# A change to a kernel

A Trainium2 kernel in raw Bass. Each change is traced through the code before it is run; then its result is given, and at the end why.

## The inputs

From the reference program:

~~~python
D_MODEL = 1024
BATCH = 1
SEQ = 2048
DEPTH = 1
MEM_LEN = 256
N_MIXERS = 2
CHUNK = 64
NORM_EPS = 1e-6
GLA_HEADS = 4
GLA_DK = (D_MODEL // 2) // GLA_HEADS
GLA_DV = D_MODEL // GLA_HEADS
GLA_GATE_RANK = 16
GLA_TAU = 16.0
HGRN_EXPAND = 128
HGRN_HEADS = D_MODEL // HGRN_EXPAND
HGRN_DF = HGRN_EXPAND
HGRN_FDIM = HGRN_HEADS * HGRN_DF
HGRN_DI = D_MODEL // HGRN_HEADS
XA_HEADS = 4
XA_DH = 128
XA_DIM = XA_HEADS * XA_DH
MLP_HIDDEN = 4 * D_MODEL
MIX_OUT_DIM = D_MODEL + XA_DIM
GLA_SPLITS = (GLA_HEADS * GLA_DK, GLA_HEADS * GLA_DK, GLA_HEADS * GLA_DV, GLA_GATE_RANK, D_MODEL, XA_DIM)
HGRN_SPLITS = (HGRN_FDIM, HGRN_FDIM, D_MODEL, D_MODEL, XA_DIM)
GLA_IN_DIM = sum(GLA_SPLITS)
HGRN_IN_DIM = sum(HGRN_SPLITS)
kernel_name = "hybrid_gla_hgrn2_memxattn_sqrelu"
_drawn_inputs = setup_inputs
def setup_inputs(seed: int = 0) -> dict:
    key = jax.random.key(seed)
    ks = jax.random.split(key, 20)
    n_gla = len(range(0, DEPTH, N_MIXERS))
    n_hgrn = len(range(1, DEPTH, N_MIXERS))
    f32 = jnp.float32
    def w(k, shape, fan_in):
        return jax.random.normal(k, shape, f32) * (fan_in ** -0.5)
    def gain(k, shape):
        return 1.0 + 0.02 * jax.random.normal(k, shape, f32)
    return {
        "x": jax.random.normal(ks[0], (BATCH, SEQ, D_MODEL), f32),
        "mem": jax.random.normal(ks[1], (BATCH, MEM_LEN, D_MODEL), f32),
        "norm_mix": gain(ks[2], (DEPTH, D_MODEL)),
        "norm_mem": gain(ks[3], (DEPTH, D_MODEL)),
        "w_kv": w(ks[4], (DEPTH, D_MODEL, 2 * XA_DIM), D_MODEL),
        "w_out": w(ks[5], (DEPTH, MIX_OUT_DIM, D_MODEL), MIX_OUT_DIM),
        "norm_mlp": gain(ks[6], (DEPTH, D_MODEL)),
        "w_up": w(ks[7], (DEPTH, D_MODEL, MLP_HIDDEN), D_MODEL),
        "w_down": w(ks[8], (DEPTH, MLP_HIDDEN, D_MODEL), MLP_HIDDEN),
        "gla_w_in": w(ks[9], (n_gla, D_MODEL, GLA_IN_DIM), D_MODEL),
        "gla_w_gate2": w(ks[10], (n_gla, GLA_GATE_RANK, GLA_HEADS * GLA_DK), GLA_GATE_RANK),
        "gla_b_gate": 0.1 * jax.random.normal(ks[11], (n_gla, GLA_HEADS * GLA_DK), f32),
        "gla_out_gain": gain(ks[12], (n_gla, GLA_DV)),
        "hgrn_w_in": w(ks[13], (n_hgrn, D_MODEL, HGRN_IN_DIM), D_MODEL),
        "hgrn_lower_bounds": 0.1 * jax.random.normal(ks[14], (DEPTH, HGRN_FDIM), f32),
        "hgrn_out_gain": gain(ks[15], (n_hgrn, HGRN_DI)),
        "final_norm": gain(ks[16], (D_MODEL,)),
    }
def setup_inputs(seed=0):
    import zlib
    import numpy as np
    out = dict(_drawn_inputs(seed))
    spreads = {}
    factors = {'norm_mix': 2.81,
     'norm_mem': 8.0,
     'norm_mlp': 9.997,
     'gla_out_gain': 18.874,
     'final_norm': 8.103}
    for name, (base, spread) in spreads.items():
        noise = np.random.default_rng([zlib.crc32(name.encode()), seed]).standard_normal(out[name].shape)
        drawn = base * np.exp(spread * noise) if base else spread * noise
        out[name] = __import__('jax').numpy.asarray(drawn.astype(out[name].dtype))
    for name, factor in factors.items():
        out[name] = (out[name] * factor).astype(out[name].dtype)
    return out
~~~

## The kernel

This version passes the check below. Parts that the changes do not touch are left out, as marked.

~~~python
from contextlib import ExitStack
import numpy as np
import concourse.bass as bass
from concourse import mybir
F32 = mybir.dt.float32
F32R = mybir.dt.float32r
BF16 = mybir.dt.bfloat16
U8 = mybir.dt.uint8
ALU = mybir.AluOpType
ACT = mybir.ActivationFunctionType
AX_X = mybir.AxisListType.X
P = 128
D = 1024
KD = D // P
# ... lines 15 to 28 left out
HIDDEN = 4 * D
# ... lines 30 to 50 left out
FCOLS = CHUNK // KD
KG = 4
# ... lines 53 to 58 left out
OPERANDS = 7
A11, A12, A22, S1, S2, S3, S4 = range(OPERANDS)
B11, B21, B22, T1, T3, T4, T2 = range(7)
PRODUCTS = [("M1", A11, B11, (0, 0)), ("M5", S1, T1, (1, 1)), ("M6", S2, T2, (0, 1)), ("M3", S4, B22, (0, 1)),
            ("M7", S3, T3, (1, 1)), ("M2", A12, B21, (0, 0)), ("M4", A22, T4, (1, 0))]
OPERANDS_OF = {name: (a, b, quarter) for name, a, b, quarter in PRODUCTS}
BEGIN = ("M1", "M2", "M5")
SUMS = (S1, S2, S3, S4)
OUT_PIECES = [[("M1", "m", 0)], [("M5", "m", 0)], [("M1", "y", 0), ("M1", "y", 2)], [("M2", "m", 0), ("M2", "y", 0)],
              [("M2", "y", 2), ("M5", "y", 0)], [("M5", "y", 2), ("M6", "m", 0)], [("M6", "y", 0), ("M6", "y", 2)],
              [("M3", "m", 0), ("M3", "y", 0)], [("M3", "y", 2), ("M7", "m", 0)], [("M7", "y", 0), ("M7", "y", 2)],
              [("M4", "m", 0), ("M4", "y", 0)], [("M4", "y", 2)]]
OUT_BANKS = {"M1": 2, "M6": 2, "M7": 2, "M4": 2, "M5": 4, "M3": 4, "M2": 6}
ORDERED = {"M2": "M1", "M3": "M6", "M7": "M5"}
Y_PLACE = {S4: 0, S3: 1, S1: 2, S2: 3}
MEM_PLACE = {S1: 0, S2: 1, S3: 2, S4: 3}
Y_LOWS = [(0, 0), (1, 0), (0, 1), (1, 1), (2, 1), (3, 1)]
UPS = HIDDEN // FCOLS
MLPS = BLOCKS // 2
FIRST_UPS = 3
UP_ORDER = ("M1", "M2", "M6", "M5", "M7", "M3", "M4")
SPLIT_ORDER = ("M1", "M2", "M5", "M6", "M7", "M3", "M4")
UP_STEPS = [(c, name) for c in range(FIRST_UPS) for name in ("M1", "M2")]
UP_STEPS += [(c, name) for name in ("M5", "M6") for c in (2, 1, 0)]
UP_STEPS += [(c, name) for c in (2, 1, 0) for name in ("M7", "M3", "M4")]
UP_SPLITS = UP_STEPS + [(c, name) for c in range(FIRST_UPS, UPS) for name in SPLIT_ORDER]
UP_STEPS += [(c, name) for c in range(FIRST_UPS, UPS) for name in UP_ORDER]
UP_AT = {step: at for at, step in enumerate(UP_SPLITS)}
UP_DONE = [c for c, name in UP_STEPS if name == "M4"]
PART = CHUNK // KG
# ... lines 89 to 98 stand in the diff
DOWN_BANKS = {"M1": 0, "M6": 0, "M7": 0, "M4": 0, "M5": 4, "M3": 4, "M2": 4}
SQUARES_AT = {6 + t: (2, t) for t in range(TILES)}
SQUARES_AT.update({13 + t: (3, t) for t in range(TILES)})
ROWS_STEPS = {16: 2, 19: 3}
NEXT_H_AT = {20: (0, 1), 21: (2, 3), 22: (4, 5), 23: (6, 7)}
# ... lines 104 to 110 stand in the diff
STEPS = 2 * (C_OUT - C_V)
V_ORDER = ("M1", "M2", "M6", "M5", "M7", "M3", "M4")
V_CHUNKS = len(V_ORDER)
V_QUARTERS = (0, 4, 7, 11, 14, 18, 21, 25, 28)
V_BANKS = {"M1": 2, "M6": 2, "M7": 2, "M4": 2, "M2": 4, "M5": 4, "M3": 4}
V_KEPT = {"M2": "M1", "M3": "M6", "M7": "M5"}
V_ROWS = {(0, 0): "M2", (0, 1): "M3", (1, 0): "M4", (1, 1): "M7"}
# ... lines 118 to 120 left out
class Signal:
    def __init__(self, sem, before, per_phase, step=1):
        self.sem, self.before, self.step = sem, before, step
        self.per_phase = per_phase if isinstance(per_phase, list) else [per_phase] * BLOCKS
    def at(self, n, k):
        return self.sem, (self.before + sum(self.per_phase[:n]) + k + 1) * self.step
# ... lines 127 to 182 left out
        for pair in range(2):
# ... lines 184 to 206 left out
def output_uses(n):
# ... lines 208 to 214 left out
    yield from products("M1")
    yield from transposed((0, 0), (1, 0))
    yield from products("M5")
# ... lines 218 to 221 left out
    yield from products("M2")
    if not is_last(n):
        yield from state_uses("su", 3)
    yield from products("M6", "M3", "M7", "M4")
# ... lines 226 to 236 left out
def state_uses(what, c):
# ... lines 238 to 240 left out
    elif what == "su":
        for p in range(2):
            yield (p if last else 3 - p), ("su", c, p)
    elif what == "o":
# ... lines 245 to 248 left out
def up_bank(c, name):
    if name == "M2":
        return 3 if c == FIRST_UPS - 1 else 6 + c % 2
# ... lines 252 to 273 left out
EARLY = UseOrder(early_uses())
USES = []
# ... lines 276 to 312 left out
def build(nc, x, mem, norm_mix, norm_mem, w_kv, w_out, norm_mlp, w_up, w_down, w_in, w_gate2, b_gate,
          out_gain, final_norm, rung_masks, identity, scan_mask, x_columns, mem_columns, w_mix, w_out_mix, w_in_hi, w_in_lo,
          w_v_hi, w_v_lo, u_kept, h_kept, x_kept, out):
    with ExitStack() as ctx:
# ... lines 317 to 569 left out
        s_hi_ready = Signal(sem("s_hi_ready"), 0, len(S_ORDER))
        s_lo_ready = Signal(sem("s_lo_ready"), 0, len(S_LOW_ORDER))
        up_loaded = [Signal(sem(f"up_loaded{s}"), 0, sum(up_slot(c) == s for c in range(UPS)), 16) for s in range(3)]
        up_hi = Signal(sem("up_hi"), 0, len(UP_STEPS))
        up_lo = Signal(sem("up_lo"), 0, len(UP_STEPS))
        up_sum_ready = Signal(sem("up_sum_ready"), 0, len(UP_SUMS))
        relu_ready = Signal(sem("relu_ready"), 0, UPS)
        square_ready = Signal(sem("square_ready"), 0, UPS)
        u_sums_ready = Signal(sem("u_sums_ready"), 0, UPS)
        u_stored = Signal(sem("u_stored"), 0, UPS, 16)
        u_sums_stored = Signal(sem("u_sums_stored"), 0, UPS, 16)
# ... lines 581 to 590 left out
        def bank_count(phase, name, more):
            bank, index = USES[phase].place[name]
            ahead = sum(USES[before].count[bank] for before in range(phase))
# ... lines 594 to 612 left out
        def early_full(name):
            bank, index = EARLY.place[name]
            return bank_full[bank], index + 1
        def early_empty(name):
            bank, index = EARLY.place[name]
            return bank_read[bank], index
        def early_read(name):
            bank, index = EARLY.place[name]
# ... lines 621 to 707 left out
        def _(sp):
# ... lines 709 to 801 left out
            def half_mix_load(j):
                place, c, half = j % MIX_PLACES, j // 2, slice(j % 2 * 256, (j % 2 + 1) * 256)
                if j < 2:
                    sp.wait_ge(*up_hi.at(0, UP_AT[2, "M4"]))
                    sp.wait_ge(*up_lo.at(0, UP_AT[2, "M4"]))
# ... lines 807 to 844 left out
            def load_mixers(n):
                for i in range(1, layout(n).end):
# ... lines 847 to 854 left out
                    elif i < layout(n).out:
# ... lines 856 to 891 left out
            def load_up(m, c):
# ... lines 893 to 896 left out
                elif c == 2:
                    for pair in range(2):
                        sp.wait_ge(*full(2 * m + 1, ("out", "M7", pair)))
                else:
                    sp.wait_ge(*up_hi.at(m, UP_AT[up_ahead(c), "M4"]))
                    sp.wait_ge(*up_lo.at(m, UP_AT[up_ahead(c), "M4"]))
# ... lines 903 to 905 left out
            def store_u(m, c):
                sp.wait_ge(*square_ready.at(m, UP_DONE.index(c)))
                sp.dma_start(u_kept[:, 0:3, c, :], u[:, 0:3, :]).then_inc(u_stored.sem, 16)
            def store_u_sums(m, c):
                sp.wait_ge(*u_sums_ready.at(m, UP_DONE.index(c)))
                sp.dma_start(u_kept[:, 3:OPERANDS, c, :], u[:, 3:OPERANDS, :]).then_inc(u_sums_stored.sem, 16)
            def load_down(m, s):
                name, quarter = DOWN_STEPS[s]
                operand, slot = OPERANDS_OF[name][0], down_slot(s)
                if s < 2:
                    sp.wait_ge(*up_hi.at(m, UP_AT[UPS - 2 + s, "M4"]))
                    sp.wait_ge(*up_lo.at(m, UP_AT[UPS - 2 + s, "M4"]))
# ... lines 918 to 921 left out
                stored = u_stored if operand < S1 else u_sums_stored
                sp.wait_ge(*stored.at(m, UP_DONE.index(DEPTH * quarter + DEPTH - 1)))
                if s == 0 and m:
                    sp.wait_ge(*up_hi.at(m, UP_AT[2, "M4"]))
                    sp.wait_ge(*up_lo.at(m, UP_AT[2, "M4"]))
                elif s == 0:
                    for place in range(MIX_PLACES):
                        sp.wait_ge(half_mix_stored[place], 32 * mix_place_uses(place))
                elif s == 1:
                    sp.wait_ge(*mlp_full(m, ("up", UPS - 1, "M5")))
# ... lines 932 to 936 left out
            def load_rows(m, b):
                sp.wait_ge(*rows_stored.at(2 * m + b, 0))
                if b:
                    for name in ("M6", "M3"):
                        sp.wait_ge(*mlp_full(m, ("up", UPS - 1, name)))
                else:
                    sp.wait_ge(*u_stored.at(m, UPS - 1))
                    sp.wait_ge(*u_sums_stored.at(m, UPS - 1))
                sp.dma_start(ends[b][:], x_kept[:, b, :, :]).then_inc(rows_back[b].sem, 16)
            def load_x_rows(b):
                if b == 2:
                    for name in ("M3", "M4"):
                        sp.wait_ge(*mlp_full(0, ("up", UPS - 1, name)))
# ... lines 950 to 952 left out
            def load_mlp(m):
                load_up(m, 2)
                store_rows(2 * m + 1)
                for at in range(len(UP_STEPS)):
                    if at == UP_AT[1, "M4"] - UP_LEAD:
                        load_up(m, 3)
                    if at == UP_AT[0, "M4"] - UP_LEAD:
                        load_up(m, 4)
                    for c in range(FIRST_UPS, UPS - 2):
                        if at == UP_AT[c, "M4"] - UP_LEAD:
# ... lines 963 to 970 stand in the diff
                        half_mix_store(DOWN_MIX_AT[at - 1])
                    if at == len(UP_STEPS) - 8:
                        load_down(m, 0)
                load_down(m, 1)
                store_u(m, UPS - 1)
                store_u_sums(m, UPS - 1)
                for s in range(2, len(DOWN_STEPS)):
# ... lines 978 to 980 left out
                    if s == 4:
                        sp.wait_ge(*relu_ready.at(m, UPS - 1))
# ... lines 983 to 986 left out
                    if m < MLPS - 1 and s == 14:
                        for name in ("M1", "M7"):
                            sp.wait_ge(*mlp_full(m, ("up", UPS - 1, name)))
# ... lines 990 to 1004 left out
            for p, landed in enumerate((first_half_loaded, raw_loaded[0].sem)):
# ... lines 1006 to 1041 left out
        def _(pool):
# ... lines 1043 to 1072 left out
            def rung_products(n, c, rung):
                if rung > PAIRS:
                    pool.wait_ge(*full(n, ("rung", c, rung - 1, 1)))
                elif c:
# ... lines 1077 to 1079 left out
                for kind, (first, count, _) in enumerate(KINDS):
# ... lines 1081 to 1083 left out
            def diagonal_products(n, c):
                if c:
                    pool.wait_ge(*full(n, ("rung", c - 1, DIAGONAL, 0)))
                elif n == 0:
# ... lines 1088 to 1097 left out
            def mixers(n):
# ... lines 1099 to 1105 left out
                def y_low(c, p):
                    pool.wait_ge(*y_hi_ready.at(n, Y_LOWS.index((c, p))))
# ... lines 1108 to 1152 left out
        def _(act):
# ... lines 1154 to 1259 left out
            def mixers(n):
                enter(mixers_phase(n))
                c_end, c_out, c_r = layout(n).end, layout(n).out, layout(n).r
                def next_chunk(i):
                    if comes_split(n, i + 1):
                        return
                    if i + 1 >= c_out:
                        split_hi_out(n, i + 1)
                    else:
                        split_hi(n, i + 1)
# ... lines 1270 to 1330 left out
                def v_high(e):
                    act.wait_ge(*v_sum_ready.at(n, SUMS.index(e)))
# ... lines 1333 to 1380 left out
                for i in range(C_Q + 1, C_V):
# ... lines 1382 to 1393 left out
                    if v_by_sums(n) and i > C_Q + 1:
                        v_high((S3, S4)[i - C_K])
# ... lines 1396 to 1423 left out
                def mem_sum_high(e):
                    act.wait_ge(*mem_sum_step.at(n, {S1: 2, S2: 2, S3: 0, S4: 3}[e]))
                    nc.scalar.activation(mem_sum_hi[e], mem_sum[:, MEM_PLACE[e], :], ACT.Copy)\
                        .then_inc(mem_sum_hi_ready.sem, 1)
                def y_sum_high(e):
                    act.wait_ge(*y_sum_ready.at(n, sums_order.index(e)))
                    if e == S3:
                        act.wait_ge(*read(n, ("su", TILES - 1, 1) if state_goes_on(n, TILES - 1) else ("o", TILES - 1, 1)))
                    nc.scalar.activation(y_sum_hi[e], y_sum[:, Y_PLACE[e], :], ACT.Copy)\
                        .then_inc(y_sum_hi_ready.sem, 1)
# ... lines 1434 to 1440 left out
                for hs in range(STEPS):
# ... lines 1442 to 1446 left out
                    if v_by_sums(n) and hs >= STEPS - 2:
                        if hs == STEPS - 1:
                            next_chunk(c_out - 1)
                    elif hs % 2 == 0:
                        next_chunk(i)
# ... lines 1452 to 1455 left out
                    before = hs - 1
                    if v_by_sums(n):
                        for name in {1: ("M1",), 3: ("M6",), 5: ("M5",), 8: ("M4",)}.get(hs, ()):
                            copy_v(name)
                    elif 0 <= before < 8 and before // 2 % 2 == 1:
                        d = before // 4
                        for t in v_tiles(before):
# ... lines 1463 to 1471 left out
                    elif hs:
# ... lines 1473 to 1475 left out
                    if hs in (12, 14):
                        mem_sum_high((S1, S2)[hs // 2 - 6])
                    if n == 1 and hs in (2, 8):
                        t_high_part(2 + hs // 8)
                def even_high_part(p):
                    if p == 0:
                        act.wait_ge(*columns_back.at(n // 2, 0))
                        act.wait_ge(*full(n, ("out", "M1", 1)))
# ... lines 1484 to 1489 left out
                def next_h_high(k):
                    act.wait_ge(*columns_scaled.at(n, k))
                    if k == 0:
                        act.wait_ge(*full(n, ("out", "M1", 1)))
                    if k == KG:
                        act.wait_ge(*full(n, ("out", "M4", 1)))
                    nc.scalar.activation(h_hi[:, k, :], columns_early[:, k, :], ACT.Copy, scale=gain_mix[:, k:k + 1])\
                        .then_inc(next_high.sem, 1)
# ... lines 1498 to 1507 left out
                next_chunk(c_out)
                for c, p in Y_LOWS[:2]:
                    y_high(c, p)
                next_chunk(c_out + 1)
# ... lines 1512 to 1517 left out
                next_chunk(c_out + 2)
                mem_sum_high(S4)
                mem_sum_high(S3)
                next_chunk(c_out + 3)
                y_sum_high(S1)
                y_sum_high(S2)
# ... lines 1524 to 1537 stand in the diff
                    for p in range(2, 4):
                        even_high_part(p)
# ... lines 1540 to 1545 stand in the diff
                        up_high(n // 2, s)
# ... lines 1547 to 1554 stand in the diff
                        next_h_high(k)
                for t in range(2, TILES):
                    act.wait_ge(*read(n, ("out", "M4", t - 2)))
                    square(xres[:, t, :], "middle", n, t)
                if n % 2:
                    for s in range(2, UP_LEAD + 1):
                        up_high(n // 2, s)
                    for g in range(KD // 2):
                        last_columns(1, g)
            def up_high(m, s):
                c, name = UP_SPLITS[s]
                operand = OPERANDS_OF[name][1]
                act.wait_ge(*up_loaded[up_slot(c)].at(m, up_load(c)))
                if s < RING:
                    act.wait_ge(*weights_used.at(2 * m + 1, PIECES * (layout(2 * m + 1).end - 2) + s // 2))
                else:
                    act.wait_ge(*mlp_full(m, ("up",) + UP_SPLITS[s - RING]))
                if operand >= T1:
                    act.wait_ge(*up_sum_ready.at(m, UP_SUMS.index((c, operand))))
                nc.scalar.activation(ring_hi[:, s % RING], up_source(c, operand), ACT.Copy).then_inc(up_hi.sem, 1)
            def mlp(m):
                enter(mlp_phase(m))
                def s_high(e):
                    if e == A22:
                        for half in range(2):
                            act.wait_ge(*read(2 * m + 1, ("hT", half, KD // 2 - 1)))
                    else:
                        act.wait_ge(*s_sum_ready.at(m, S_SUM_ORDER.index((e, 1))))
                    nc.scalar.activation(up_operand[e][0], s_sum[e], ACT.Copy).then_inc(s_hi_ready.sem, 1)
                def keep_part(c, name):
                    e = {"M1": 0, "M6": 1, "M5": 2}[name]
                    if c == 2:
                        act.wait_ge(*rows_stored.at(2 * m + 1, 0))
                    elif c > 2:
                        act.wait_ge(*relu_ready.at(m, UP_DONE.index(up_ahead(c))))
# ... lines 1590 to 1612 stand in the diff
                    if s < 2:
                        for before in range(2):
                            act.wait_ge(*mlp_full(m, ("up",) + UP_SPLITS[len(UP_SPLITS) - RING + KG * s + 2 * piece + before]))
                    else:
                        act.wait_ge(*down_used.at(m, PIECES * (s - 2) + piece))
                    nc.scalar.activation(w_hi[:, slot, at], raw[:, slot, at], ACT.Copy).then_inc(down_hi.sem, 1)
                def u_high(s, piece):
                    slot, at = down_slot(s), slice(piece * DEPTH // PIECES, (piece + 1) * DEPTH // PIECES)
                    act.wait_ge(*u_loaded[slot].at(m, s // 2))
                    if s < 2:
                        for name in ("M2",) if s == 0 else ("M6", "M7"):
                            act.wait_ge(*mlp_full(m, ("up", UPS - 1, name)))
# ... lines 1625 to 1627 left out
                def split_down(s):
                    for piece in range(PIECES):
                        down_high(s, piece)
                        u_high(s, piece)
                up_high(m, 6)
                keep_part(0, "M1")
                up_high(m, 7)
                s_high(S1)
                keep_part(1, "M1")
# ... lines 1637 to 1665 stand in the diff
                    nc.scalar.activation(h_hi[:, k, :], columns_late[:, k, :], ACT.Copy, scale=gain_mix[:, k:k + 1])\
                        .then_inc(next_high.sem, 1)
                def half_square(t, half):
                    at, place = slice(half * D // 2, (half + 1) * D // 2), NORMS.index(("final", m, TILES + t))
                    if half:
                        act.wait_ge(*((halves_squared, t) if t else ssq_ready.early(place - 1)))
# ... lines 1672 to 1680 left out
                for s, (name, quarter) in enumerate(DOWN_STEPS):
                    if s + 1 < len(DOWN_STEPS):
                        split_down(s + 1)
                    elif m < MLPS - 1:
                        for piece in range(PIECES):
                            split_hi_piece(2 * m + 2, 0, piece)
                    if m < MLPS - 1:
# ... lines 1688 to 1698 left out
                        for k in NEXT_H_AT.get(s, ()):
                            next_h_high(k)
                    if (name, quarter) == ("M4", 0):
                        for t in range(TILES):
                            act.wait_ge(*mlp_read(m, ("down", "M2", t)))
                            square(ends[0][:, t, :], "final", m, t)
                    if (name, quarter) == ("M4", 2) and m == MLPS - 1:
                        for t in range(TILES):
                            act.wait_ge(*mlp_read(m, ("down", "M7", t)))
# ... lines 1708 to 1720 left out
        def _(dve):
# ... lines 1722 to 1832 left out
            def mixers(n):
                enter(mixers_phase(n))
                c_end, c_out, c_r = layout(n).end, layout(n).out, layout(n).r
                def next_chunk(i):
                    if i + 1 >= c_out:
                        split_lo_out(n, i + 1)
                    elif not comes_split(n, i + 1):
                        split_lo(n, i + 1)
                    if n == 0 and not C_Q < i < C_V:
                        mix_sums(i + 1)
# ... lines 1843 to 1976 left out
                def v_low(e):
                    dve.wait_ge(*v_high_ready.at(n, SUMS.index(e)))
                    dve.wait_ge(*v_sum_ready.at(n, {S1: 1, S2: 3, S3: 2, S4: 3}[e]))
# ... lines 1980 to 2063 left out
                def mem_sums(step):
                    s1, s2, s3, s4 = (mem_sum[:, MEM_PLACE[e], :] for e in (S1, S2, S3, S4))
# ... lines 2066 to 2070 left out
                def y_sums(*which):
                    a11, a21 = (rows[:].rearrange("p c x -> p (c x)") for rows in (scratch, y_rows))
                    a12, a22 = (late_rows[:, 2 * t:2 * t + 2, :].rearrange("p c x -> p (c x)") for t in range(2))
                    s1, s2, s3, s4 = (y_sum[:, Y_PLACE[e], :] for e in (S1, S2, S3, S4))
                    for e in which:
                        to, a, b, op = {S1: (s1, a21, a22, ALU.add), S2: (s2, s1, a11, ALU.subtract),
                                        S3: (s3, a11, a21, ALU.subtract), S4: (s4, a12, s2, ALU.subtract)}[e]
                        if e == S1:
                            for p in range(2):
                                dve.wait_ge(*read(n, ("oT", TILES - 1, p)))
                        elif e != S3:
                            dve.wait_ge(*y_sum_ready.at(n, {S2: 0, S4: 1}[e]))
                        nc.vector.tensor_tensor(to, a, b, op).then_inc(y_sum_ready.sem, 1)
                def mem_sum_low(e):
                    dve.wait_ge(*mem_sum_hi_ready.at(n, sums_order.index(e)))
# ... lines 2086 to 2089 left out
                def y_sum_low(e):
                    dve.wait_ge(*y_sum_hi_ready.at(n, sums_order.index(e)))
                    dve.wait_ge(*y_sum_ready.at(n, {S1: 1, S2: 2, S4: 2, S3: 3}[e]))
# ... lines 2093 to 2103 left out
                for hs in range(STEPS):
# ... lines 2105 to 2113 left out
                    if v_by_sums(n) and hs >= STEPS - 2:
                        if hs == STEPS - 1:
                            next_chunk(c_out - 1)
                    elif hs % 2 == 0:
                        next_chunk(i)
# ... lines 2119 to 2126 left out
                    if v_by_sums(n) and hs == 0:
                        v_low(S4)
                    if v_by_sums(n):
                        for name in {2: ("M2",), 5: ("M7",), 7: ("M3",)}.get(hs, ()):
# ... lines 2131 to 2135 left out
                    elif hs:
# ... lines 2137 to 2145 left out
                    if hs in (13, 15):
                        mem_sum_low((S1, S2)[hs // 2 - 6])
                silu(KD - 1)
                next_chunk(c_out)
# ... lines 2150 to 2152 left out
                next_chunk(c_out + 1)
# ... lines 2154 to 2156 left out
                next_chunk(c_out + 2)
                for p in range(2):
                    gate_output(TILES - 1, p)
                y_sums(S1, S2)
                next_chunk(c_out + 3)
# ... lines 2162 to 2164 left out
                next_chunk(c_out + 4)
                def add_product(name, pairs=(0, 1)):
                    row, col = OPERANDS_OF[name][2]
                    for pair in pairs:
                        if name in ORDERED:
                            dve.wait_ge(*read(n, ("out", ORDERED[name], pair)))
                        t, cols = 2 * row + pair, slice(512 * col, 512 * (col + 1))
                        dve.wait_ge(*full(n, ("out", name, pair)))
                        nc.vector.tensor_tensor(xres[:, t, cols], bank(("out", name, pair)), xres[:, t, cols], ALU.add)\
                            .then_inc(bank_read[bank_of(("out", name, pair))], 1)
                def norm_ms(t):
                    mean_square("middle", n, t)
                def norm_scale(t):
                    scale_tile(xres[:, t, :], hn[:, t, :], "middle", n, t)
                def next_h_low(k):
                    next_low(n + 1, k)
                def even_low_part(p):
                    dve.wait_ge(*even_high.at(n // 2, p))
                    high, low = up_operand[A11 if p < 2 else A12]
                    at = slice(2 * (p % 2), 2 * (p % 2) + 2)
                    nc.vector.tensor_tensor(low[:, at, :], columns_early[:, 2 * p:2 * p + 2, :], high[:, at, :].bitcast(F32),
                                            ALU.subtract).then_inc(even_low.sem, 1)
                def scale_column(b, k):
                    if k == 0:
                        dve.wait_ge(*(read(0, ("rows", 1)) if b == 1 else mlp_read(0, ("rows", 3))))
                    if k % 2 == 0:
                        dve.wait_ge(*columns_loaded[k // 2].at(b - 1, 0))
                    nc.vector.tensor_tensor(columns(b)[:, k, :], columns(b)[:, k, :], rows_next[:], ALU.mult)\
# ... lines 2193 to 2203 stand in the diff
                y_sum_low(S3)
                next_chunk(c_out + 7)
                add_product("M2")
                add_product("M6")
# ... lines 2208 to 2232 stand in the diff
                    up_low(m, 2)
                    for t in range(2, TILES):
                        norm_scale(t)
                    up_sum(m, 1, T1, T3)
                    up_low(m, 3)
                    up_low(m, 4)
# ... lines 2239 to 2255 stand in the diff
                        norm_scale(t)
                restart()
            def next_low(b, k):
                dve.wait_ge(*next_high.at(b - 1, k))
                nc.vector.scalar_tensor_tensor(
                    out=h_lo[:, k, :], in0=columns(b)[:, k, :], scalar=gain_mix[:, k:k + 1],
                    in1=h_hi[:, k, :].bitcast(F32), op0=ALU.mult, op1=ALU.subtract).then_inc(h_low_ready.sem, 1)
            def up_sum(m, c, *which):
                b11, b12, b21, b22 = (up_parts(c)[:, KG * k:KG * (k + 1), f, :] for k in range(2) for f in range(2))
                for e in which:
                    to, a, b = {T1: (b11, b12, b11), T3: (b12, b22, b12), T2: (b11, b22, b11), T4: (b21, b21, b11)}[e]
                    index = UP_SUMS.index((c, e))
                    if e in (T2, T4):
                        dve.wait_ge(*up_sum_ready.at(m, UP_SUMS.index((c, T1 if e == T2 else T2))))
                    nc.vector.tensor_tensor(to, a, b, ALU.subtract).then_inc(up_sum_ready.sem, 1)
            def up_low(m, s):
                c, name = UP_SPLITS[s]
                dve.wait_ge(*up_hi.at(m, s))
                nc.vector.tensor_tensor(ring_lo[:, s % RING], up_source(c, OPERANDS_OF[name][1]),
                                        ring_hi[:, s % RING].bitcast(F32), ALU.subtract).then_inc(up_lo.sem, 1)
            def up_low_and_sums(m, s):
                c, name = UP_SPLITS[s]
                up_low(m, s)
                if name == "M1":
                    up_sum(m, c, T1, T3)
                elif name == "M5":
                    up_sum(m, c, T2, T4)
            def h_sum(m, e, half=None):
                at = slice(0, BLOCK) if half is None else slice(half * HALF, (half + 1) * HALF)
                a11, a12, a21, a22, s1 = (w[:, :, at] for w in (columns_early[:, 0:KG, :], columns_early[:, KG:KD, :], a21_sum,
                                                               a22_sum, s1_sum))
                to, a, b, op = {S1: (s1, a21, a22, ALU.add), S3: (a21, a11, a21, ALU.subtract),
                                S2: (a11, a22, a21, ALU.subtract), S4: (a12, a12, a11, ALU.subtract)}[e]
                if e == S1:
                    for g in range(KD // 2):
                        dve.wait_ge(*read(2 * m + 1, ("hT", half, g)))
                elif e == S3:
                    dve.wait_ge(*even_low.at(m, 3))
                    dve.wait_ge(*s_sum_ready.at(m, S_SUM_ORDER.index((S1, half))))
                elif e == S2:
                    dve.wait_ge(*s_sum_ready.at(m, S_SUM_ORDER.index((S3, 1))))
                else:
                    dve.wait_ge(*s_sum_ready.at(m, S_SUM_ORDER.index((S2, 1))))
                nc.vector.tensor_tensor(to, a, b, op).then_inc(s_sum_ready.sem, 1)
            def mlp(m):
                enter(mlp_phase(m))
                def s_low(e):
                    dve.wait_ge(*s_hi_ready.at(m, S_ORDER.index(e)))
                    behind = {S2: S4, A22: S2}.get(e, e)
                    dve.wait_ge(*s_sum_ready.at(m, S_SUM_ORDER.index((behind, 1))))
                    high, lower = up_operand[e]
                    nc.vector.tensor_tensor(lower, s_sum[e], high.bitcast(F32), ALU.subtract).then_inc(s_lo_ready.sem, 1)
                def add_part(c, name):
                    e, kept = {"M2": (0, "M1"), "M7": (2, "M5"), "M3": (1, "M6")}[name]
                    dve.wait_ge(*mlp_full(m, ("up", c, name)))
                    dve.wait_ge(*mlp_read(m, ("up", c, kept)))
                    nc.vector.tensor_tensor(up_home(c, e), bank(("up", c, name)), up_home(c, e), ALU.add)\
                        .then_inc(bank_read[bank_of(("up", c, name))], 1)
                def u_sums(c):
                    at = UP_DONE.index(c)
                    dve.wait_ge(*square_ready.at(m, at))
                    if at:
                        dve.wait_ge(*u_sums_stored.at(m, at - 1))
                    a11, a12, a22, s1, s2, s3, s4, a21 = (u[:, e, :] for e in range(OPERANDS + 1))
                    link(nc.vector.tensor_tensor(s1, a21, a22, ALU.add))
                    nc.vector.tensor_tensor(s3, a11, a21, ALU.subtract)
                    link(nc.vector.tensor_tensor(s2, s1, a11, ALU.subtract))
                    nc.vector.tensor_tensor(s4, a12, s2, ALU.subtract).then_inc(u_sums_ready.sem, 1)
# ... lines 2324 to 2337 left out
                def split_down(s):
                    for piece in range(PIECES):
                        down_low(s, piece)
                        u_low(s, piece)
                def add_down(name, t):
                    b, col = OPERANDS_OF[name][2]
                    cols = slice(512 * col, 512 * (col + 1))
                    if name == "M1" or name == "M5":
# ... lines 2346 to 2354 left out
                    nc.vector.scalar_tensor_tensor(out=to, in0=to, scalar=rstd[:, col:col + 1], in1=gain_fin[:],
                                                   op0=ALU.mult, op1=ALU.mult).then_inc(out_ready.sem, 1)
                h_sum(m, S1, 1)
                up_low(m, 5)
                h_sum(m, S3, 1)
# ... lines 2360 to 2399 stand in the diff
                    if quarter == 0 and s:
                        for t in range(TILES):
                            add_down(DOWN_STEPS[s - 1][0], t)
                    if s + 1 < len(DOWN_STEPS):
                        split_down(s + 1)
                    elif m < MLPS - 1:
# ... lines 2406 to 2459 left out
        def _(pe):
# ... lines 2461 to 2568 left out
            def mixers(n):
                enter(mixers_phase(n))
                c_end, c_out, c_r = layout(n).end, layout(n).out, layout(n).r
# ... lines 2572 to 2727 left out
                def out_part(i, piece, pairs=(0, 1)):
# ... lines 2729 to 2733 left out
                    if operand in sums_order:
                        ready = y_sum_lo_ready if part == "y" else mem_sum_lo_ready
                        pe.wait_ge(*ready.at(n, sums_order.index(operand)))
                    for pair in pairs:
                        if part == "m":
                            pe.wait_ge(*empty(n, ("out", name, pair)))
                        elif operand not in sums_order:
                            c, p = {A11: 0, A12: 0, A22: 2}[operand] + pair, int(operand != A11)
                            pe.wait_ge(*mix_ready.at(n, Y_LOWS.index((c, p))))
# ... lines 2743 to 2791 left out
                def v_quarter(quarter):
# ... lines 2793 to 2800 left out
                    if piece == 0:
                        pe.wait_ge(*empty(n, ("v", name, pair)))
                        if operand in SUMS:
                            pe.wait_ge(*v_low_ready.at(n, SUMS.index(operand)))
# ... lines 2805 to 2888 left out
            def mlp(m):
                enter(mlp_phase(m))
                def up_product(s):
# ... lines 2892 to 2896 left out
                    if operand in S_ORDER and c == 2:
                        pe.wait_ge(*s_hi_ready.at(m, S_ORDER.index(operand)))
                        pe.wait_ge(*s_lo_ready.at(m, S_LOW_ORDER.index(operand)))
# ... lines 2900 to 3001 left out
~~~

## The check

Each version is built for the chip and then run in the instruction-level simulator with its race detector on. The run must end, and the outputs must be finite and agree with the reference within bounds. A version can fail by a data race, a semaphore race, a deadlock, NaN or inf, wrong values, a read of memory that it has not written, or a refusal by the build. The simulator fills memory that was never written with NaN and refuses most reads of bytes that still belong to an earlier tile.

## Change 1, to the kernel above

~~~diff
--- before.py
+++ after.py
@@ -89,10 +89,10 @@
 RING = 2 * CHUNK // PART
 UP_LEAD = 5
 UP_SUMS = [(c, e) for c, name in UP_SPLITS if name in ("M1", "M5") for e in ((T1, T3) if name == "M1" else (T2, T4))]
-UP_ENDS = {15: 2, 20: 1, 25: 0, 30: 3, 36: 4, **{UP_AT[c, "M4"] + 1: c for c in range(5, UPS)}}
+UP_ENDS = {15: 2, 20: 1, 25: 0, 30: 3, **{UP_AT[c, "M4"] + 1: c for c in range(4, UPS)}}
 FIRST_STEPS = 9
 S_SUM_ORDER = ((S1, 0), (S3, 0), (S1, 1), (S3, 1), (S2, 1), (S4, 1))
-S_ORDER, S_LOW_ORDER = (S1, S3, S2, S4, A22), (S1, S2, S3, S4, A22)
+S_ORDER, S_LOW_ORDER = (S1, S3, A22, S2, S4), (S1, S2, S3, S4, A22)
 QUARTERS = 4
 DEPTH = UPS // QUARTERS
 DOWN_STEPS = [(name, quarter) for name, _, _, _ in PRODUCTS for quarter in range(QUARTERS)]
@@ -104,7 +104,8 @@
 OUT_MIX = 6
 OUT_MIX_SLOT = (0, 1, 2, 0, 1, 1)
 DOWN_MIX = 2 * UPS
-DOWN_MIX_AT = {18 + 5 * j // 2: j for j in range(DOWN_MIX)}
+MIX_STEPS = (0, 3, 4)
+DOWN_MIX_AT = {UP_AT[FIRST_UPS + j // 3, "M1"] + MIX_STEPS[j % 3]: j for j in range(DOWN_MIX)}
 MIX_PLACES = 3
 def mix_place_uses(place):
     return len(range(place, DOWN_MIX, MIX_PLACES))
@@ -963,8 +964,8 @@
                             load_up(m, c + 2)
                     if at - 1 in UP_ENDS:
                         store_u(m, UP_ENDS[at - 1])
-                    if at - 3 in UP_ENDS:
-                        store_u_sums(m, UP_ENDS[at - 3])
+                    if at - 2 in UP_ENDS:
+                        store_u_sums(m, UP_ENDS[at - 2])
                     if m == 0 and at + 3 in DOWN_MIX_AT:
                         half_mix_load(DOWN_MIX_AT[at + 3])
                     if m == 0 and at - 1 in DOWN_MIX_AT:
@@ -1524,14 +1525,17 @@
                 next_chunk(c_out + 4)
                 next_chunk(c_out + 5)
                 y_sum_high(S4)
-                y_sum_high(S3)
                 for c, p in Y_LOWS[4:]:
                     y_high(c, p)
+                y_sum_high(S3)
                 next_chunk(c_out + 6)
                 next_chunk(c_out + 7)
                 if n % 2:
                     for p in range(2):
                         even_high_part(p)
+                else:
+                    for k in range(2):
+                        next_h_high(k)
                 next_chunk(c_out + 8)
                 next_chunk(c_out + 9)
                 if n % 2:
@@ -1540,6 +1544,9 @@
                 for t in range(2):
                     act.wait_ge(*read(n, ("out", "M3", t)))
                     square(xres[:, t, :], "middle", n, t)
+                if n % 2 == 0:
+                    for k in range(2, KG):
+                        next_h_high(k)
                 next_chunk(c_end - 2)
                 if n % 2:
                     for s in range(2):
@@ -1547,8 +1554,6 @@
                     for g in range(KD // 2):
                         last_columns(0, g)
                 else:
-                    for k in range(KG):
-                        next_h_high(k)
                     for piece in range(PIECES):
                         split_hi_piece(n + 1, 0, piece)
                     for k in range(KG, KD):
@@ -1590,23 +1595,31 @@
                     act.wait_ge(*mlp_full(m, ("up", c, name)))
                     nc.scalar.activation(up_home(c, e), bank(("up", c, name)), ACT.Copy)\
                         .then_inc(bank_read[bank_of(("up", c, name))], 1)
-                def make_u(c):
+                def last_relu(c):
                     before = UP_DONE.index(c) - 1
                     if before >= 0:
-                        act.wait_ge(*u_stored.at(m, before))
                         act.wait_ge(*u_sums_ready.at(m, before))
                     act.wait_ge(*mlp_full(m, ("up", c, "M4")))
                     nc.scalar.activation(u[:, A21, :], bank(("up", c, "M4")), ACT.Relu)\
                         .then_inc(bank_read[bank_of(("up", c, "M4"))], 1)
+                def part_relus(c):
+                    before = UP_DONE.index(c) - 1
+                    if before >= 0:
+                        act.wait_ge(*u_stored.at(m, before))
                     for name in ("M2", "M7", "M3"):
                         act.wait_ge(*mlp_read(m, ("up", c, name)))
                     for e in range(3):
                         last = nc.scalar.activation(u[:, e, :], up_home(c, e), ACT.Relu)
                     last.then_inc(relu_ready.sem, 1)
+                def squares(c):
                     act.wait_ge(*mlp_read(m, ("up", c, "M4")))
                     nc.scalar.activation(u[:, A21, :], u[:, A21, :], ACT.Square)
-                    act.wait_ge(*relu_ready.at(m, before + 1))
+                    act.wait_ge(*relu_ready.at(m, UP_DONE.index(c)))
                     nc.scalar.activation(u[:, 0:3, :], u[:, 0:3, :], ACT.Square).then_inc(square_ready.sem, 1)
+                def make_u(c):
+                    last_relu(c)
+                    part_relus(c)
+                    squares(c)
                 def down_high(s, piece):
                     slot, at = down_slot(s), slice(piece * CHUNK // PIECES, (piece + 1) * CHUNK // PIECES)
                     act.wait_ge(*down_loaded[slot].at(m, s // 2))
@@ -1637,29 +1650,51 @@
                 up_high(m, 8)
                 s_high(S3)
                 keep_part(2, "M1")
+                s_high(A22)
                 s_high(S2)
                 up_high(m, 9)
                 keep_part(2, "M5")
                 keep_part(1, "M5")
                 up_high(m, 10)
-                s_high(S4)
                 up_high(m, 11)
                 keep_part(0, "M5")
                 up_high(m, 12)
-                s_high(A22)
+                s_high(S4)
                 up_high(m, 13)
                 up_high(m, 14)
-                for at, (c, name) in enumerate(UP_STEPS):
+                for at, (c, name) in enumerate(UP_STEPS[:UP_AT[FIRST_UPS, "M1"]]):
                     if at < FIRST_STEPS:
                         continue
-                    if at + UP_LEAD + 1 < len(UP_STEPS):
-                        up_high(m, at + UP_LEAD + 1)
+                    up_high(m, at + UP_LEAD + 1)
                     if name in ("M1", "M5", "M6"):
                         keep_part(c, name)
                     if at in UP_ENDS:
                         make_u(UP_ENDS[at])
-                    if at == len(UP_STEPS) - 3:
-                        split_down(0)
+                def more_high(s):
+                    if s < len(UP_STEPS):
+                        up_high(m, s)
+                for c in range(FIRST_UPS, UPS):
+                    s = UP_AT[c, "M1"]
+                    up_high(m, s + 6)
+                    if s in UP_ENDS:
+                        last_relu(UP_ENDS[s])
+                    more_high(s + 7)
+                    if s in UP_ENDS:
+                        part_relus(UP_ENDS[s])
+                    keep_part(c, "M1")
+                    if s in UP_ENDS:
+                        squares(UP_ENDS[s])
+                    more_high(s + 8)
+                    more_high(s + 9)
+                    keep_part(c, "M6")
+                    if s + 2 in UP_ENDS:
+                        make_u(UP_ENDS[s + 2])
+                    keep_part(c, "M5")
+                    if s + 4 in UP_ENDS:
+                        make_u(UP_ENDS[s + 4])
+                    for ahead in range(s + 10, s + 13):
+                        more_high(ahead)
+                split_down(0)
                 make_u(UPS - 1)
                 def next_h_high(k):
                     act.wait_ge(*columns_scaled.at(1, k))
@@ -2193,11 +2228,15 @@
                         .then_inc(columns_scaled.sem, 1)
                 dve.wait_ge(*xres_loaded.at(n, 0))
                 add_product("M1")
-                y_sums(S4, S3)
+                y_sums(S4)
                 y_sum_low(S2)
                 next_chunk(c_out + 5)
+                y_sums(S3)
                 add_product("M5")
                 mem_sum_low(S4)
+                if n % 2 == 0:
+                    for k in range(2):
+                        scale_column(n + 1, k)
                 next_chunk(c_out + 6)
                 y_sum_low(S4)
                 mem_sum_low(S3)
@@ -2208,25 +2247,27 @@
                 next_chunk(c_out + 8)
                 add_product("M3")
                 next_chunk(c_out + 9)
-                add_product("M7")
+                add_product("M7", (0,))
+                if n % 2 == 0:
+                    for k in range(2, KG):
+                        scale_column(n + 1, k)
+                add_product("M7", (1,))
                 for t in range(2):
                     norm_ms(t)
                 if n % 2:
-                    for p in range(4):
+                    m = n // 2
+                    even_low_part(0)
+                    for t in range(2):
+                        norm_scale(t)
+                    even_low_part(1)
+                    next_chunk(c_end - 2)
+                    for p in range(2, 4):
                         even_low_part(p)
-                else:
-                    for k in range(KG):
-                        scale_column(n + 1, k)
-                next_chunk(c_end - 2)
-                for t in range(2):
-                    norm_scale(t)
-                if n % 2:
-                    m = n // 2
                     up_low(m, 0)
+                    add_product("M4", (0,))
+                    up_low(m, 1)
+                    add_product("M4", (1,))
                     up_sum(m, 0, T1, T3)
-                    up_low(m, 1)
-                    for pair in range(2):
-                        add_product("M4", (pair,))
                     norm_ms(2)
                     h_sum(m, S1, 0)
                     norm_ms(3)
@@ -2239,17 +2280,20 @@
                     up_sum(m, 2, T1, T3)
                     h_sum(m, S3, 0)
                 else:
+                    next_chunk(c_end - 2)
+                    for k in range(2):
+                        next_h_low(k)
                     split_lo_piece(n + 1, 0, 0)
-                    for k in range(KG):
+                    for k in range(2, KG):
                         next_h_low(k)
+                    for t in range(2):
+                        norm_scale(t)
+                    for k in range(KG, KD):
+                        scale_column(n + 1, k)
                     split_lo_piece(n + 1, 0, 1)
                     for k in range(KG, KD):
-                        scale_column(n + 1, k)
-                    add_product("M4", (0,))
-                    next_h_low(KG)
-                    add_product("M4", (1,))
-                    for k in range(KG + 1, KD):
                         next_h_low(k)
+                    add_product("M4")
                     for t in range(2, TILES):
                         norm_ms(t)
                     for t in range(2, TILES):
@@ -2360,40 +2404,65 @@
                 s_low(S1)
                 up_low(m, 6)
                 up_low(m, 7)
+                h_sum(m, S2)
                 add_part(2, "M2")
-                h_sum(m, S2)
                 up_sum(m, 2, T2, T4)
                 up_low(m, 8)
-                h_sum(m, S4)
                 up_low(m, 9)
                 s_low(S2)
                 up_sum(m, 1, T2, T4)
                 up_low(m, 10)
                 up_sum(m, 0, T2, T4)
+                h_sum(m, S4)
+                up_low(m, 11)
                 s_low(S3)
-                up_low(m, 11)
                 up_low(m, 12)
                 s_low(S4)
-                add_part(0, "M2")
                 up_low(m, 13)
                 s_low(A22)
-                add_part(1, "M2")
-                for at, (c, name) in enumerate(UP_STEPS):
+                for c in range(2):
+                    add_part(c, "M2")
+                for at, (c, name) in enumerate(UP_STEPS[:UP_AT[FIRST_UPS, "M1"]]):
                     if at < FIRST_STEPS:
                         continue
-                    if at + UP_LEAD < len(UP_STEPS):
-                        up_low_and_sums(m, at + UP_LEAD)
+                    up_low_and_sums(m, at + UP_LEAD)
                     if name == "M7":
                         add_part(c, "M7")
                     elif name == "M4":
                         add_part(c, "M3")
-                    elif name == "M5" and c >= FIRST_UPS:
-                        add_part(c, "M2")
                     if at - 2 in UP_ENDS:
                         u_sums(UP_ENDS[at - 2])
+                def more_low(s):
+                    if s < len(UP_STEPS):
+                        up_low_and_sums(m, s)
+                def more_mixes(at):
                     if m == 0 and at in DOWN_MIX_AT:
                         half_mix_sums(DOWN_MIX_AT[at])
-                split_down(0)
+                for c in range(FIRST_UPS, UPS):
+                    s = UP_AT[c, "M1"]
+                    up_low_and_sums(m, s + 5)
+                    up_low_and_sums(m, s + 6)
+                    if s - 1 in UP_ENDS:
+                        u_sums(UP_ENDS[s - 1])
+                    more_low(s + 7)
+                    more_mixes(s)
+                    if s in UP_ENDS:
+                        u_sums(UP_ENDS[s])
+                    more_low(s + 8)
+                    add_part(c, "M2")
+                    more_mixes(s + 3)
+                    more_low(s + 9)
+                    add_part(c, "M7")
+                    more_mixes(s + 4)
+                    if c == UPS - 1:
+                        split_down(0)
+                    more_low(s + 10)
+                    if s + 2 in UP_ENDS:
+                        u_sums(UP_ENDS[s + 2])
+                    add_part(c, "M3")
+                    if s + 4 in UP_ENDS:
+                        u_sums(UP_ENDS[s + 4])
+                    more_low(s + 11)
                 u_sums(UPS - 1)
                 restart()
                 for s, (name, quarter) in enumerate(DOWN_STEPS):
~~~

### Trace

1. The hunks, in the diff's order:
   - `UP_ENDS`: the entry for chunk 4 moves from 36 to `UP_AT[4, "M4"] + 1`.
   - `S_ORDER`: A22 moves to third place, which changes the counts waited for on `s_hi_ready`.
   - `DOWN_MIX_AT`: new step numbers for the half mixes.
   - SP queue: `store_u_sums` moves from `at - 3` to `at - 2`.
   - ACT `mixers`: `y_sum_high(S3)` moves after two `y_high` calls, and the first four `next_h_high` calls come earlier for even n.
   - ACT `mlp`: `make_u` is split into `last_relu`, `part_relus` and `squares`; `s_high(A22)` comes earlier and `s_high(S4)` later; the loop over steps is unrolled per chunk.
   - DVE `mixers`: `y_sums(S3)`, `scale_column`, `even_low_part`, `next_h_low`, `norm_scale` and `add_product("M7")`/`("M4")` are reordered.
   - DVE `mlp`: `h_sum(m, S2)` moves before `add_part(2, "M2")`; `h_sum(m, S4)` moves from before `up_low(m, 9)` to after `up_sum(m, 0, T2, T4)`; `s_low(S3)` moves after `up_low(m, 11)`; the loop is unrolled per chunk.

2. Step numbers. `UP_STEPS` has 6 first steps (0 to 5), M5 at 6, 7, 8, M6 at 9, 10, 11, then M7, M3, M4 for c = 2, 1, 0 at 12 to 20. From c = 3 on there are seven steps each, so `UP_AT[c, "M1"]` is 21, 28, 35 and so on, and `UP_AT[c, "M4"] + 1` is the next chunk's M1 step. `UP_ENDS` is then 15:2, 20:1, 25:0, 30:3, 35:4, 42:5. Are all entries consumed on ACT? The first loop runs 9 to 20 and takes 15 and 20. For c = 3, `s + 4` = 25; for c = 4, `s + 2` = 30; from c = 5, `s` itself is a key. The last key equals `len(UP_STEPS)`, and `make_u(UPS - 1)` after the loop covers it. Each chunk's u is made once.

3. On DVE, `at - 2` takes 15 at step 17. Key 20 is taken by `s - 1` at s = 21, 25 by `s + 4`, 30 by `s + 2`, and the later keys by `s`. The order of chunks 2, 1, 0, 3, 4 matches `UP_DONE`. This closes.

4. Split coverage. ACT issues `up_high` 15 to 26 in the first loop, then 27, 28, 29, 30 and 31 to 33 for c = 3, and starts c = 4 at 34. DVE issues `up_low` 14 to 25, then 26 to 32, then 33 onward. There is no gap and no duplicate, and the last chunk is cut off by `s < len(UP_STEPS)`.

5. Half mixes. The positions are 21, 24, 25, 28, 31, 32 and so on. SP loads at position − 3 and stores at position + 1. For j = 3 (position 28) the load is at 25, and the same place (j = 0) was stored at 22. `more_mixes(s)`, `(s + 3)` and `(s + 4)` match `MIX_STEPS`. The counts agree.

6. The order of S operands on ACT. `s_high` now runs S1, S3, A22, S2, S4, which is the new `S_ORDER`, so `S_ORDER.index(e)` gives the right count to DVE and PE. On DVE, `s_low` runs S1, S2, S3, S4, A22, which matches `S_LOW_ORDER`. The counts on these two semaphores agree. Whether the buffer written by `s_high(A22)` shares bytes with older data is in lines left out.

7. The order of `h_sum` on DVE. The increments run (S1,0), (S3,0) in `mixers`, then in `mlp` `h_sum(m, S1, 1)`, `h_sum(m, S3, 1)`, `h_sum(m, S2)`, `h_sum(m, S4)`. That is the order of `S_SUM_ORDER`, so the indices still name the right sums.

8. Does every `s_low` wait for a sum that precedes it on its own queue? The function reads `behind = {S2: S4, A22: S2}.get(e, e)` and then `dve.wait_ge(*s_sum_ready.at(m, S_SUM_ORDER.index((behind, 1))))`. For `s_low(S1)` the index is 2, value 3 at m = 0; `h_sum(m, S1, 1)` is earlier. For `s_low(S2)` `behind` is S4, index 5, so the value is 6 at m = 0.

9. The new DVE order after `up_low(m, 7)` is `h_sum(m, S2)`, `add_part(2, "M2")`, `up_sum(m, 2, T2, T4)`, `up_low(m, 8)`, `up_low(m, 9)`, `s_low(S2)`, `up_sum(m, 1, T2, T4)`, `up_low(m, 10)`, `up_sum(m, 0, T2, T4)`, `h_sum(m, S4)`. At `s_low(S2)` the increments of `s_sum_ready` so far are (S1,0), (S3,0), (S1,1), (S3,1), (S2,1), five in all. The sixth is made by `h_sum(m, S4)`, four calls later on the same DVE queue.

10. Could another place supply the sixth? `h_sum` increments through `.then_inc(s_sum_ready.sem, 1)`. The `mixers` hunks issue only `h_sum(m, S1, 0)` and `h_sum(m, S3, 0)`. The old call `h_sum(m, S4)` between `up_low(m, 8)` and `up_low(m, 9)` is removed. The definition of `s_low` lies outside every hunk, so its map from S2 to S4 remains. The Trainium skill's PSUM page states that the VectorE queue is strict FIFO, so a later VectorE instruction cannot overtake the blocked one. The wait for 6 with a count of 5 never ends.

11. Do the others stop too? `s_high(S4)` on ACT waits for index 5 of the same semaphore and stops. PE needs `s_lo_ready` for S2 at (2, M6), step 9, and stops there. No engine can raise the count.

12. The remaining places, briefly. The new `s_low(S3)`, `s_low(S4)` and `s_low(A22)` come after all their sums. In `y_sums`, S3 follows S4 in both the old and the new order and reads `scratch` and `y_rows`, neither written by the S4 subtraction. The ACT order S1, S2, S4, S3 is unchanged. `scale_column` for k = 0, 1, then 2 to 3, then 4 to 7 keeps its count order. `even_low_part(0)` to `(3)` stay in order, and `h_sum(m, S3, 0)` still comes after them.

13. Weighing. The stalled wait in `s_low(S2)` is met in the first `mlp(0)` on every schedule, before any output of the MLP exists. The possible reuse of a buffer by the earlier `s_high(A22)` is not shown and comes behind it in certainty. The forecast is that VectorE waits for its own later instruction and the kernel deadlocks.

Verdict before the run: it deadlocks (chance of passing: 3 in 100).

### Result

The version deadlocked.

~~~text
DeadlockException: Deadlock detected!
simulate(): machine quiescent with 22 timeline(s) still parked — deadlock:
  core 0 I-14782: parked on SemWait { wait: SyncWait { sync_type: semaphore, id: 226, ant_name: Some("s_lo_ready"), wait_mode: sem_ge_imm, wait_value: Some(2), wait_reg: None }, receive_overhead_ns: 12 }
  core 0 I-1773: parked on SemWait { wait: SyncWait { sync_type: semaphore, id: 162, ant_name: Some("ms_ready"), wait_mode: sem_ge_imm, wait_value: Some(19), wait_reg: None }, receive_overhead_ns: 35 }
  core 0 I-3118: parked on SemWait { wait: SyncWait { sync_type: semaphore, id: 232, ant_name: Some("up_sum_ready"), wait_mode: sem_ge_imm, wait_value: Some(9), wait_reg: None }, receive_overhead_ns: 8 }
[cut]
~~~

## Trying a fix

Steps 9 to 11 found it: `s_lo_ready` parked at 2 is PE wanting S2; `up_sum_ready` at 9 is `up_high(m, 10)`, stranded behind `s_low(S2)`. The `ms_ready` owner is not printed; the list is cut. `h_sum(m, S4)` must precede `s_low(S2)`; its wait likely protects bytes S4 reads.

~~~diff
--- before.py
+++ after.py
@@ -2410,9 +2410,9 @@
                 up_low(m, 8)
                 up_low(m, 9)
+                h_sum(m, S4)
                 s_low(S2)
                 up_sum(m, 1, T2, T4)
                 up_low(m, 10)
                 up_sum(m, 0, T2, T4)
-                h_sum(m, S4)
                 up_low(m, 11)
                 s_low(S3)
~~~

`h_sum(m, S4)` waits only for the S2 sum, already issued, and raises `s_sum_ready` to 6 before `s_low(S2)` asks for it. The order of increments stays that of `S_SUM_ORDER`, and S4 still follows `up_low(m, 9)`. The remaining risk is a second fault that the deadlock hid, chiefly the earlier `s_high(A22)`, whose destination is in left-out lines, or the unrolled chunk loops. Their printed counts agree, so a pass is likelier than not. Chance of passing: 77 in 100.

The patched version passed the check.

The pass confirms that `h_sum(m, S4)` ahead of `s_low(S2)` ends the deadlock, and the check found no second fault behind it; it was not run on a chip. The patch cures the fault. It gives up the change's later place for `h_sum(m, S4)`, behind both `up_sum` calls. Moving `s_low(S2)` below that call would also supply the sixth count. Why S2 waits for S4 remains a guess at left-out lines.

## Why change 1 failed

A wait for a count needs every counted increment issued ahead of it when the increments come from the same queue. The rule comes from the code's counts, with the Trainium skill's PSUM page for the strict FIFO of VectorE. Before the change `h_sum(m, S4)` stood before `up_low(m, 9)`, ahead of `s_low(S2)`, and that place kept the wait satisfiable. By these a chip would hang too (not run).

The trace in hindsight. The forecast was right, decided by steps 8 to 10. One step is false. Step 11 says "`s_high(S4)` on ACT waits for index 5 of the same semaphore and stops". ScalarE issues `up_high(m, 10)` before `s_high(S4)`, and that call waits for the T2 sum of chunk 1, whose `up_sum` stands behind the blocked `s_low(S2)`. So ScalarE never reaches `s_high(S4)`. Step 6 left open whether `s_high(A22)` reuses bytes; the patched version keeps that place, and the simulator accepted it.

To carry over. When a call that increments a counted semaphore is moved on an engine's queue, list every later wait on that count in the same queue, including waits for another operand's sum through a remap such as `behind`, and recount what has been issued before each.
